# A change to a kernel

A Trainium2 kernel in Tile. Each change is traced through the code before it is run; then its result is given, and at the end why.

## The reference

~~~python
import math
import jax, jax.numpy as jnp
from jax import lax
import numpy as np
D_MODEL = 1024
BATCH = 1
SEQ = 512
DEPTH = 1
PLE_DIM = 256
HEAD_DIM = 64
A_Q_HEADS = 8
A_KV_HEADS = 2
A_GROUP = A_Q_HEADS // A_KV_HEADS
A_WINDOW = 128
B_HEADS = 8
B_PATTERNS = ((128, 1), (512, 4), (2048, 16))
N_HEADS_TOTAL = A_Q_HEADS + B_HEADS
A_Q = A_Q_HEADS * HEAD_DIM
A_KV = A_KV_HEADS * HEAD_DIM
B_W = B_HEADS * HEAD_DIM
D_IN = A_Q + 2 * A_KV + 3 * B_W
D_MIX = A_Q + B_W
D_FF = 2816
NUM_BUCKETS = 32
MAX_DISTANCE = 2048
BLOCK = 128
EPS = 1e-6
NEG_INF = -1e30
kernel_name = "hymba_swa_sink_dilated_macaron_layer"
def rms_norm(x, g):
    xf = x.astype(jnp.float32)
    y = xf * lax.rsqrt(jnp.mean(xf * xf, axis=-1, keepdims=True) + EPS)
    return (y * g.astype(jnp.float32)).astype(x.dtype)
def swiglu(x, w_gu, w_down):
    g, u = jnp.split(x @ w_gu, 2, axis=-1)
    return (jax.nn.silu(g) * u) @ w_down
def t5_bucket(dist):
    max_exact = NUM_BUCKETS // 2
    n = jnp.maximum(dist, 0)
    nf = jnp.maximum(n, 1).astype(jnp.float32)
    large = max_exact + (jnp.log(nf / max_exact) / math.log(MAX_DISTANCE / max_exact)
                         * (NUM_BUCKETS - max_exact)).astype(jnp.int32)
    large = jnp.minimum(large, NUM_BUCKETS - 1)
    return jnp.where(n < max_exact, n, large)
def banded_attention(q, k, v, rel_bias, max_dist, stride):
    n, L, hkv, grp, dh = q.shape
    bq = math.gcd(L, BLOCK)
    nb = L // bq
    nk = bq + max_dist
    pad = ((0, 0), (max_dist, 0), (0, 0), (0, 0))
    k_pad = jnp.pad(k, pad)
    v_pad = jnp.pad(v, pad)
    key_idx = jnp.arange(nb)[:, None] * bq + jnp.arange(nk)[None, :]
    kb = k_pad[:, key_idx]
    vb = v_pad[:, key_idx]
    qb = q.reshape(n, nb, bq, hkv, grp, dh)
    logits = jnp.einsum('nbqhgd,nbkhd->nbhgqk', qb, kb,
                        preferred_element_type=jnp.float32) * (dh ** -0.5)
    rel = jnp.arange(bq)[:, None] + max_dist - jnp.arange(nk)[None, :]
    bias = rel_bias[t5_bucket(rel * stride)].astype(jnp.float32)
    bias = bias.reshape(bq, nk, hkv, grp).transpose(2, 3, 0, 1)
    in_band = (rel >= 0) & (rel <= max_dist)
    key_pos = key_idx - max_dist
    valid = in_band[None] & (key_pos >= 0)[:, None, :]
    logits = jnp.where(valid[None, :, None, None], logits + bias, NEG_INF)
    m = jnp.max(logits, axis=-1)
    pr = jnp.exp(logits - m[..., None])
    s = jnp.sum(pr, axis=-1)
    o = jnp.einsum('nbhgqk,nbkhd->nbqhgd', pr, vb.astype(jnp.float32))
    o = o.reshape(n, L, hkv, grp, dh)
    m = m.transpose(0, 1, 4, 2, 3).reshape(n, L, hkv, grp)
    s = s.transpose(0, 1, 4, 2, 3).reshape(n, L, hkv, grp)
    return o, m, s
def to_classes(t, r):
    b, s = t.shape[:2]
    rest = t.shape[2:]
    t = jnp.moveaxis(t.reshape((b, s // r, r) + rest), 2, 1)
    return t.reshape((b * r, s // r) + rest)
def from_classes(t, b, r):
    n, L = t.shape[:2]
    rest = t.shape[2:]
    t = jnp.moveaxis(t.reshape((b, r, L) + rest), 1, 2)
    return t.reshape((b, L * r) + rest)
def sink_swa_gqa(q_a, k_a, v_a, sinks, rel_bias_a):
    b, s, _ = q_a.shape
    q = q_a.reshape(b, s, A_KV_HEADS, A_GROUP, HEAD_DIM)
    k = k_a.reshape(b, s, A_KV_HEADS, HEAD_DIM)
    v = v_a.reshape(b, s, A_KV_HEADS, HEAD_DIM)
    o, m, den = banded_attention(q, k, v, rel_bias_a, A_WINDOW - 1, 1)
    sink = sinks.reshape(A_KV_HEADS, A_GROUP).astype(jnp.float32)
    m_all = jnp.maximum(m, sink)
    scale = jnp.exp(m - m_all)
    total = den * scale + jnp.exp(sink - m_all)
    o = o * (scale / total)[..., None]
    return o.reshape(b, s, A_Q)
def dilated_mixture(q_b, k_b, v_b, rel_bias_b):
    b, s, _ = q_b.shape
    q = q_b.reshape(b, s, B_HEADS, 1, HEAD_DIM)
    k = k_b.reshape(b, s, B_HEADS, HEAD_DIM)
    v = v_b.reshape(b, s, B_HEADS, HEAD_DIM)
    outs, maxes, dens = [], [], []
    for window, dil in B_PATTERNS:
        o, m, den = banded_attention(to_classes(q, dil), to_classes(k, dil), to_classes(v, dil),
                                     rel_bias_b, window // dil, dil)
        outs.append(from_classes(o, b, dil))
        maxes.append(from_classes(m, b, dil))
        dens.append(from_classes(den, b, dil))
    m_stack = jnp.stack(maxes)
    m_all = jnp.max(m_stack, axis=0)
    w = jnp.exp(m_stack - m_all)
    num = jnp.sum(w[..., None] * jnp.stack(outs), axis=0)
    den_all = jnp.sum(w * jnp.stack(dens), axis=0)
    return (num / den_all[..., None]).reshape(b, s, B_W)
def setup_inputs(seed: int = 0) -> dict:
    key = jax.random.key(seed)
    ks = jax.random.split(key, 24)
    f32 = jnp.float32
    def w(k, shape, fan_in):
        return jax.random.normal(k, shape, f32) * (fan_in ** -0.5)
    def gain(k, shape):
        return 1.0 + 0.05 * jax.random.normal(k, shape, f32)
    def small(k, shape, scale=0.02):
        return scale * jax.random.normal(k, shape, f32)
    D = D_MODEL
    return {
        "x": jax.random.normal(ks[0], (BATCH, SEQ, D), f32),
        "p": jax.random.normal(ks[1], (DEPTH, BATCH, SEQ, PLE_DIM), f32),
        "rel_bias": small(ks[2], (NUM_BUCKETS, N_HEADS_TOTAL), 0.5),
        "ffn1_pre_g": gain(ks[3], (DEPTH, D)),
        "ffn1_w_gu": w(ks[4], (DEPTH, D, 2 * D_FF), D),
        "ffn1_w_down": w(ks[5], (DEPTH, D_FF, D), D_FF),
        "ffn1_post_g": gain(ks[6], (DEPTH, D)),
        "attn_pre_g": gain(ks[7], (DEPTH, D)),
        "w_in": w(ks[8], (DEPTH, D, D_IN), D),
        "b_in": small(ks[9], (DEPTH, D_IN)),
        "sinks": small(ks[10], (DEPTH, A_Q_HEADS), 0.5),
        "w_out": w(ks[11], (DEPTH, D_MIX, D), D_MIX),
        "b_out": small(ks[12], (DEPTH, D)),
        "attn_post_g": gain(ks[13], (DEPTH, D)),
        "ffn2_pre_g": gain(ks[14], (DEPTH, D)),
        "ffn2_w_gu": w(ks[15], (DEPTH, D, 2 * D_FF), D),
        "ffn2_w_down": w(ks[16], (DEPTH, D_FF, D), D_FF),
        "ffn2_post_g": gain(ks[17], (DEPTH, D)),
        "ple_pre_g": gain(ks[18], (DEPTH, D)),
        "w_ple_gate": w(ks[19], (DEPTH, D, D), D),
        "w_ple_proj": w(ks[20], (DEPTH, PLE_DIM, D), PLE_DIM),
        "ple_post_g": gain(ks[21], (DEPTH, D)),
    }
def reference(x, p, rel_bias, ffn1_pre_g, ffn1_w_gu, ffn1_w_down, ffn1_post_g,
              attn_pre_g, w_in, b_in, sinks, w_out, b_out, attn_post_g,
              ffn2_pre_g, ffn2_w_gu, ffn2_w_down, ffn2_post_g,
              ple_pre_g, w_ple_gate, w_ple_proj, ple_post_g):
    h = x
    splits = [A_Q, A_Q + A_KV, A_Q + 2 * A_KV, A_Q + 2 * A_KV + B_W, A_Q + 2 * A_KV + 2 * B_W]
    for i in range(DEPTH):
        f = swiglu(rms_norm(h, ffn1_pre_g[i]), ffn1_w_gu[i], ffn1_w_down[i])
        h = h + 0.5 * rms_norm(f, ffn1_post_g[i])
        z = rms_norm(h, attn_pre_g[i]) @ w_in[i] + b_in[i]
        q_a, k_a, v_a, q_b, k_b, v_b = jnp.split(z, splits, axis=-1)
        out_a = sink_swa_gqa(q_a, k_a, v_a, sinks[i], rel_bias[:, :A_Q_HEADS])
        out_b = dilated_mixture(q_b, k_b, v_b, rel_bias[:, A_Q_HEADS:])
        mix = jnp.concatenate([out_a, out_b], axis=-1).astype(x.dtype)
        att = mix @ w_out[i] + b_out[i]
        h = h + rms_norm(att, attn_post_g[i])
        f = swiglu(rms_norm(h, ffn2_pre_g[i]), ffn2_w_gu[i], ffn2_w_down[i])
        h = h + 0.5 * rms_norm(f, ffn2_post_g[i])
        gate = jax.nn.sigmoid(rms_norm(h, ple_pre_g[i]) @ w_ple_gate[i])
        e = p[i] @ w_ple_proj[i]
        h = h + rms_norm(gate * e, ple_post_g[i])
    return h
_drawn_inputs = setup_inputs
def setup_inputs(seed=0):
    import zlib
    import numpy as np
    out = dict(_drawn_inputs(seed))
    spreads = {}
    factors = {'sinks': 8.0,
     'ffn2_pre_g': 2.912,
     'ffn2_post_g': 4.168,
     'ple_pre_g': 19.184,
     'ple_post_g': 3.035}
    for name, (base, spread) in spreads.items():
        noise = np.random.default_rng([zlib.crc32(name.encode()), seed]).standard_normal(out[name].shape)
        drawn = base * np.exp(spread * noise) if base else spread * noise
        out[name] = __import__('jax').numpy.asarray(drawn.astype(out[name].dtype))
    for name, factor in factors.items():
        out[name] = (out[name] * factor).astype(out[name].dtype)
    return out
~~~

## The kernel

This version passes the check below. Parts that the changes do not touch are left out, as marked.

~~~python
import math
from contextlib import ExitStack
import numpy as np
import concourse.bass as bass
import concourse.tile as tile
from concourse import mybir
from concourse.masks import make_identity
from concourse._compat import with_exitstack
F32 = mybir.dt.float32
F32R = mybir.dt.float32r
AF = mybir.ActivationFunctionType
ALU = mybir.AluOpType
S, D, FF, DIN = 512, 1024, 2816, 2304
P, NT, NK, NFF = 128, 4, 8, 22
EPS = 1e-6
MASKED = -8e30
# ... lines 17 to 24 left out
def bias_constants():
    b = _buckets(512)
    out = []
    for n, far in ((640, 511), (384, 255)):
        pick = np.zeros((32, n), np.float32)
        add = np.full((8, n), MASKED, np.float32)
        for r in range(n):
# ... lines 32 to 36 left out
            if c:
                pick[b[d], r] = 8.0
                add[:, r] = 8.0 * math.log(c)
        out += [pick, add]
    return out
@with_exitstack
def hybrid_layer(ctx: ExitStack, tc: tile.TileContext, x, p, rel_bias, ffn1_pre_g, ffn1_w_gu, ffn1_w_down,
# ... lines 44 to 48 left out
    psp = ctx.enter_context(tc.tile_pool(name="ps", bufs=1, space=bass.MemoryType.PSUM))
# ... lines 50 to 54 left out
    PS = psp.tile([P, 8, 512], F32, name="banks", tag="banks")
    XH = sb([P, NK, 512], F32R, "xh")
    XL = sb([P, NK, 512], F32R, "xl")
    HB = sb([P, 2, NFF, 512], F32R, "hb")
    WR = sb([P, 8, 1024], F32R, "wr")
    RAW = sb([P, 3, 1024], F32, "raw")
    FB = sb([P, 7 * 1024], F32, "fb")
    BC = sb([P, 3, 1024], F32, "bc")
    ident = sb([P, P], F32, "ident")
    bfeat = sb([P, 18], F32, "bfeat")
# ... lines 65 to 75 left out
    def mm(o, l, r, start, stop):
        nc.tensor.matmul(o, l, r, start=start, stop=stop)
    def f32(a):
        return a.bitcast(F32)
    def ht(u):
        return (HB[:, 0, 2 * u:2 * u + 2, :].rearrange("p a b -> p (a b)"),
                HB[:, 1, 2 * u:2 * u + 2, :].rearrange("p a b -> p (a b)"))
    ring = [(WR[:, 2 * i, :], WR[:, 2 * i + 1, :]) for i in range(4)]
    W = {}
    state = {"raw": 0, "lo": nc.vector}
    def source(key):
        kind, i = key[0], key[1]
        if kind in ("g1", "u1", "g2", "u2"):
            w = ffn1_w_gu if kind[1] == "1" else ffn2_w_gu
            off = (FF if kind[0] == "u" else 0) + i * P
            return dram(w, off, [[2 * FF, P], [P * 2 * FF, NK], [1, P]])
        if kind == "z":
            return dram(w_in, i * P, [[DIN, P], [P * DIN, NK], [1, P]])
        if kind == "vb":
            return dram(w_in, 2 * i * P * DIN + VB_COL, [[DIN, P], [P * DIN, 2], [1, 512]])
        w = {"d1": ffn1_w_down, "d2": ffn2_w_down, "o": w_out, "gate": w_ple_gate, "ple": w_ple_proj}[kind]
        return dram(w, i * P * D, [[D, P], [1, D]])
    def prep(key, slot):
        hi, lo = slot
        raw = RAW[:, state["raw"] % 3, :]
        state["raw"] += 1
        src = source(key)
        dst = raw
        if key[0] in ("g1", "u1", "g2", "u2", "z"):
            dst = raw.rearrange("p (k c) -> p k c", k=NK)
        elif key[0] == "vb":
            dst = raw.rearrange("p (k c) -> p k c", k=2)
        nc.sync.dma_start(dst, src)
        nc.scalar.copy(hi, raw)
        state["lo"].tensor_tensor(lo, raw, f32(hi), op=ALU.subtract)
        W[key] = slot
    todo = []
    free = list(ring)
    retired = []
    def pump():
        while todo and free:
            prep(todo.pop(0), free.pop(0))
    def release(key):
        slot = W.pop(key)
        if not any(slot is r for r in retired):
            free.append(slot)
        pump()
    def kview(slot, k):
        return slot[0][:, k * P:(k + 1) * P], slot[1][:, k * P:(k + 1) * P]
    def wstat(o, slot, k, cols, start, stop):
        wh, wl = kview(slot, k)
        mm(o, wh, XH[:, k, cols], start, False)
        mm(o, wh, XL[:, k, cols], False, False)
        mm(o, wl, XH[:, k, cols], False, stop)
    def xstat(outs, ah, al, wh, wl, start, stop):
        n = len(outs)
        for i in range(n):
            mm(outs[i], ah, wh[:, i * 512:(i + 1) * 512], start, False)
        for i in range(n):
            mm(outs[i], ah, wl[:, i * 512:(i + 1) * 512], False, False)
        for i in range(n):
            mm(outs[i], al, wh[:, i * 512:(i + 1) * 512], False, stop)
    def slot2(i):
        return PS[:, 2 * i:2 * i + 2, :]
    def flat(a):
        return a.rearrange("p a b -> p (a b)")
    cnt = {"h": 0, "x": 0, "s": 0}
    def buf(kind):
        i = cnt[kind]
        cnt[kind] += 1
        base = {"x": 0, "h": 3}[kind] + i % 3
        return FB[:, base * 1024:(base + 1) * 1024]
    def col():
        i = cnt["s"] % 32
        cnt["s"] += 1
        return small[:, i:i + 1]
    def rstd(src, junk, half):
        ms, r = col(), col()
        nc.scalar.activation(junk, src, AF.Square, scale=1.0 / (16.0 if half else 32.0), accum_out=ms)
        nc.gpsimd.tensor_scalar(ms, ms, 4 * EPS if half else EPS, None, op0=ALU.add)
        nc.gpsimd.tensor_tensor(r, ms, neghalf, op=ALU.pow)
        return r
    def load_h(t, src=None):
        h = buf("h")
# ... lines 160 to 173 stand in the diff
    def transpose_x(t, xs, slot):
# ... lines 175 to 184 stand in the diff
    def gu_half(ffn, ff, slot, cols):
        ps = slot2(slot)
        for i, kind in enumerate("gu"):
# ... lines 188 to 193 stand in the diff
        nc.scalar.activation(sg, ps[:, 0, :], AF.Silu)
        nc.vector.tensor_tensor(sg, sg, ps[:, 1, :], op=ALU.mult)
        nc.scalar.copy(HB[:, 0, ff, :], sg)
        nc.vector.tensor_tensor(HB[:, 1, ff, :], sg, f32(HB[:, 0, ff, :]), op=ALU.subtract)
    def gu_slot(ff):
        return {0: 0, 1: 2, 2: 3}.get(ff, (ff + 2) % 4)
    def down_part(ffn, t, k, slot, w):
        cols = slice(t * P, (t + 1) * P)
        ps = slot2(slot)
        xstat([ps[:, 0, :], ps[:, 1, :]], HB[:, 0, k, cols], HB[:, 1, k, cols], w[0], w[1], k == 0, k == NFF - 1)
    halfA, halfB, full = slice(0, 256), slice(256, 512), slice(0, 512)
    HEAD_FF = 3
    todo += [("ple", 0), ("ple", 1)]
# ... lines 207 to 222 stand in the diff
        for t in range(NT):
# ... lines 224 to 229 stand in the diff
    for _ in range(2):
        prep(todo.pop(0), free.pop(0))
    xts.append(load_h(2, x))
    xss[2] = pre(2, xts[2], g_pre, buf("x"))
    xts.append(load_h(3, x))
    for t in range(NT):
        ps = slot2(t)
        for k in range(2):
            c = slice(k * 512 + t * P, k * 512 + (t + 1) * P)
            w = W[("ple", k)]
            xstat([ps[:, 0, :], ps[:, 1, :]], pT[0][:, c], pT[1][:, c], w[0], w[1], k == 0, k == 1)
# ... lines 241 to 246 stand in the diff
    def ffn(n, wait_tr, after_first, extra_slots):
# ... lines 248 to 269 stand in the diff
                down_part(n, t, k, t, W[("d" + n, k)])
            release(("d" + n, k))
# ... lines 272 to 277 stand in the diff
                    release(("d" + n, k))
            finish(t)
    rb, br = FB[0:32, 4096:4112], FB[0:18, 4224:4352]
    tabs = [(640, pick_b, add_b, 8, tbb, 5120), (384, pick_a, add_a, 0, tba, 3072)]
    def tables_load():
        nc.sync.dma_start(rb, rel_bias)
        for n, pick, add, h0, dst, base in tabs:
            nc.sync.dma_start(FB[0:32, base:base + n], pick)
            nc.sync.dma_start(FB[0:8, base + 640 if n == 384 else 4352:(base + 640 if n == 384 else 4352) + n], add)
        nc.sync.dma_start(br, b_in.rearrange("(f c) -> f c", c=P))
        nc.sync.dma_start(psink, dram(sinks, 0, [[0, P], [1, 8]]))
        nc.vector.tensor_scalar(nsink, psink, -1.0, None, op0=ALU.mult)
    def tables(slot, slot_after):
        ps = slot2(slot)
        nc.tensor.transpose(PS[:, 2 * slot_after, 0:18], br, ident[:18, :18])
        nc.vector.tensor_copy(bfeat, PS[:, 2 * slot_after, 0:18])
        for n, pick, add, h0, dst, base in tabs:
            pk, ab = FB[0:32, base:base + n], (base + 640 if n == 384 else 4352)
            ad = FB[0:8, ab:ab + n]
            for c in range(0, n, 512):
                w = min(512, n - c)
                o = ps[0:8, 0, 0:w] if w == 512 else (ps[0:8, 1, 0:w] if w == 128 else ps[0:8, 1, 128:128 + w])
                mm(o, rb[:, h0:h0 + 8], pk[:, c:c + w], True, True)
# ... lines 301 to 311 stand in the diff
        nc.scalar.activation(spare, neghalf, func)
    def first_extra():
        table_of(AF.Exp)
        free.extend([ht(0), ht(1)])
        retired.extend([free[-1], free[-2]])
        pump()
# ... lines 318 to 340 stand in the diff
            w = W[("vb", k // 2)]
# ... lines 342 to 347 stand in the diff
        rv = raw.rearrange("p (h c) -> p h c", c=64)
        vt = vtile(t)
# ... lines 350 to 359 stand in the diff
    g_pre = bcast(1, ffn2_pre_g)
    MH, ML = HB[:, 0, 6:14, :], HB[:, 1, 6:14, :]
    VAT = HB[:, 0, 4:6, :].rearrange("p a (b g s c) -> p (a b) g s c", b=2, g=2, s=2)
    qslot = [ht(9)[0], ht(9)[1]]
    kslot = [ht(7), ht(8)]
    pt_b = [(ht(10)[0], ht(10)[1]), ht(5), ht(6)]
    ptb2 = [HB[:, 1, 4, :], HB[:, 1, 5, :]]
    def heads(a):
        return a.rearrange("p (h c) -> p h c", h=2)
    def tab(s):
        if s >= 4:
            return FB[:, 6144 + (s % 2) * 512:6656 + (s % 2) * 512]
        return FB[:, 6144:7168] if s % 2 == 0 else FB[:, 5120:6144]
    def pa(s, j):
        base = (s % 2) * 4096 + j * 896
        return FB[:, base:base + 896]
    def load_tab(s):
        if s < 4:
            nc.sync.dma_start(tab(s).rearrange("p (h c) -> p h c", h=2),
                              dram(tbb, 2 * s * P * 640 + 127, [[639, P], [P * 640, 2], [1, 512]]))
        else:
            nc.sync.dma_start(tab(s).rearrange("p (h c) -> p h c", h=2),
                              dram(tba, 2 * (s - 4) * P * 384 + 127, [[383, P], [P * 384, 2], [1, 256]]))
    def z_mm(f, bank, k0, k1):
        for k in range(k0, k1):
# ... lines 385 to 406 stand in the diff
        return raw
    def va_transpose(raw, bank):
        for t in range(NT):
            nc.tensor.transpose(PS[:, bank, t * P:(t + 1) * P], raw[:, t * P:(t + 1) * P], ident)
        v = PS[:, bank, :].rearrange("p (t g c) -> p t g c", t=4, g=2)
        nc.scalar.copy(VAT[:, :, :, 0, :], v)
        nc.vector.tensor_tensor(VAT[:, :, :, 1, :], v, f32(VAT[:, :, :, 0, :]), op=ALU.subtract)
    OFFB = [0, 128, 384, 768]
    stat = {}
    def stats(n):
        i = cnt.setdefault("st", 0)
        cnt["st"] += 1
        return small[:, 32 + (i % 8) * 4:32 + (i % 8) * 4 + n]
    def qk_b(s, j):
        q, kh, kl = heads(qslot[s % 2])[:, j, :], heads(kslot[s % 2][0])[:, j, :], heads(kslot[s % 2][1])[:, j, :]
        Pm = FB[:, j * 1280:(j + 1) * 1280]
        tb = tab(s)[:, j * 512:(j + 1) * 512]
        nm, rs = stats(4), stats(4)
        for i in range(NT):
            w = max(256, (i + 1) * P)
            o = (PS[:, 3, 0:256], PS[:, 3, 256:512], PS[:, 4, 0:384], PS[:, 5, :])[i]
            qi = q[:, i * P:(i + 1) * P]
            mm(o, qi, kh[:, :w], True, False)
            mm(o, qi, kl[:, :w], False, True)
        for i in range(NT):
            o = (PS[:, 3, 0:256], PS[:, 3, 256:512], PS[:, 4, 0:384], PS[:, 5, :])[i]
            n = (i + 1) * P
            pi = Pm[:, OFFB[i]:OFFB[i] + n]
            nc.vector.tensor_tensor_reduce(out=pi, in0=o[:, :n], in1=tb[:, 384 - i * P:512], scale=-0.125,
                                           scalar=3.0e38, op0=ALU.add, op1=ALU.min, accum_out=nm[:, i:i + 1])
            nc.scalar.activation(pi, pi, AF.Exp, bias=nm[:, i:i + 1], scale=-1.0, accum_out=rs[:, i:i + 1])
        nc.vector.reciprocal(rs, rs)
        for i in range(NT):
            pi = Pm[:, OFFB[i]:OFFB[i] + (i + 1) * P]
            nc.vector.tensor_scalar(pi, pi, rs[:, i:i + 1], None, op0=ALU.mult)
    def tr_b(s, j):
        Pm = FB[:, j * 1280:(j + 1) * 1280]
# ... lines 444 to 460 stand in the diff
        h = 2 * s + j
        o = PS[:, 2, :]
        parts = [(0, hi, 0, 512, 0), (1, hi, 512, 384, 128), (2, bh, 0, 256, 256), (3, hi, 896, 128, 384)]
        n = 0
        for kb, t, c, w, oc in parts:
            v = vtile(kb)[:, h, :, :].rearrange("p s c -> p (s c)")
# ... lines 467 to 482 stand in the diff
        h = 2 * (s - 4) + j
        q, kh, kl = heads(qslot[s % 2])[:, j, :], heads(kslot[0][0])[:, g, :], heads(kslot[0][1])[:, g, :]
        Pm = pa(s, j)
        tb = tab(s)[:, j * 256:(j + 1) * 256]
        nm, rs = stats(4), stats(4)
        es = stats(4)
        def sview(i):
            return PS[:, 4 + i // 2, (i % 2) * 256:(i % 2 + 1) * 256]
        for i in range(NT):
            k0 = max(0, i - 1) * P
            qi = q[:, i * P:(i + 1) * P]
            mm(sview(i), qi, kh[:, k0:k0 + 256], True, False)
            mm(sview(i), qi, kl[:, k0:k0 + 256], False, True)
        for i in range(NT):
            n = 128 if i == 0 else 256
            c = 0 if i == 0 else i * 256 - 128
            pi = Pm[:, c:c + n]
            nc.vector.tensor_tensor_reduce(out=pi, in0=sview(i)[:, :n], in1=tb[:, 256 - n:256], scale=-0.125,
                                           scalar=nsink[:, h:h + 1], op0=ALU.add, op1=ALU.min,
                                           accum_out=nm[:, i:i + 1])
            nc.scalar.activation(pi, pi, AF.Exp, bias=nm[:, i:i + 1], scale=-1.0, accum_out=rs[:, i:i + 1])
        nc.scalar.activation(es, nm, AF.Exp, bias=psink[:, h:h + 1])
        nc.vector.tensor_tensor(rs, rs, es, op=ALU.add)
        nc.vector.reciprocal(rs, rs)
        for i in range(NT):
            n = 128 if i == 0 else 256
            c = 0 if i == 0 else i * 256 - 128
            pi = Pm[:, c:c + n]
            nc.vector.tensor_scalar(pi, pi, rs[:, i:i + 1], None, op0=ALU.mult)
    PTA = [ht(10), ht(8)]
    def tr_a(s, n):
        blks = range(0, 4) if n == 0 else range(4, 7)
        for b in blks:
            for j in range(2):
                c = (b - blks[0]) * 256 + j * P
                nc.tensor.transpose(PS[:, 6 + c // 512, c % 512:c % 512 + P], pa(s, j)[:, b * P:(b + 1) * P], ident)
# ... lines 519 to 526 stand in the diff
            o = PS[:, 2 + i // 2, (i % 2) * 256:(i % 2 + 1) * 256]
            v = VAT[:, kb, g, :, :].rearrange("p s c -> p (s c)")
            hi, lo = PTA[0] if n < 4 else PTA[1]
            c = (n % 4) * 256
# ... lines 531 to 545 stand in the diff
        ps = slot2(wslot[t])
        cols = slice(t * P, (t + 1) * P)
        w = W[("o", order[m][1])]
        xstat([ps[:, 0, :], ps[:, 1, :]], MH[:, m, cols], ML[:, m, cols], w[0], w[1], m == 0, m == 7)
    def q_at(s, f):
        return lambda b: q_evac(s, f, b)
# ... lines 552 to 579 stand in the diff
    for n, (s, j) in enumerate(heads_b):
        qk_b(s, j)
        if j == 1 and s < 2:
            load_tab(s + 2)
        if n >= 2:
            pv_b(*heads_b[n - 2], pts.pop(n - 2))
        fill()
        if n >= 1:
            pts[n - 1] = tr_b(*heads_b[n - 1])
        fill()
    load_tab(4)
    load_tab(5)
    for s in range(4, 8):
# ... lines 593 to 602 stand in the diff
        if s > 4:
            tr_a(s - 1, 1)
# ... lines 605 to 619 stand in the diff
    fill()
    pv_a(7)
    fill()
# ... lines 623 to 629 stand in the diff
        ps = flat(slot2(wslot[t]))
        a = buf("x")
        nc.vector.tensor_tensor(a, ps, b_o, op=ALU.add)
        h = post(t, a, g_post, False, a, ps)
        store_h(t, h)
        xss[t] = pre(t, h, g_pre, a)
# ... lines 636 to 646 stand in the diff
        out_post(t)
    def tr_second(t):
        if t >= 2:
            transpose_x(t, xss.pop(t), wslot[t])
    ffn("2", tr_second, lambda: None, ring_more)
    g_post = bcast(0, ffn2_post_g)
    g_pre = bcast(1, ple_pre_g)
    def last_extra():
        table_of(AF.Sigmoid)
        free.extend([ht(0), ht(1)])
        retired.extend([free[-1], free[-2]])
        pump()
        for k in range(6):
            prep(("gate", k), ht(2 + k))
        todo.extend([("gate", 6), ("gate", 7)])
    xss = {}
    hts = {}
    def finish2(t):
        y = buf("x")
# ... lines 666 to 681 stand in the diff
        parts = [slice(0, 512), slice(512, 1024)] if t < NT - 1 else [slice(0, 512), slice(512, 768), slice(768, 1024)]
        sums = []
        for n, c in enumerate(parts):
            for k in range(NK):
# ... lines 686 to 692 stand in the diff
            nc.scalar.activation(ps[:, c], y[:, c], AF.Square, scale=1.0 / 32.0, accum_out=ms)
            nc.vector.tensor_tensor(y[:, c], y[:, c], g_ple[:, c], op=ALU.mult)
            if n == 0:
                nc.gpsimd.tensor_scalar(ms, ms, EPS, None, op0=ALU.add)
            else:
                nc.gpsimd.tensor_tensor(ms, ms, sums[-1], op=ALU.add)
            sums.append(ms)
        r = col()
        nc.gpsimd.tensor_tensor(r, sums[-1], neghalf, op=ALU.pow)
        for c in (slice(0, 512), slice(512, 1024)):
            nc.vector.scalar_tensor_tensor(h[:, c], y[:, c], r, h[:, c], op0=ALU.mult, op1=ALU.add)
            nc.sync.dma_start(out[t * P:(t + 1) * P, c], h[:, c])
_INS = ['x', 'p', 'rel_bias', 'ffn1_pre_g', 'ffn1_w_gu', 'ffn1_w_down', 'ffn1_post_g', 'attn_pre_g', 'w_in', 'b_in',
        'sinks', 'w_out', 'b_out', 'attn_post_g', 'ffn2_pre_g', 'ffn2_w_gu', 'ffn2_w_down', 'ffn2_post_g',
        'ple_pre_g', 'w_ple_gate', 'w_ple_proj', 'ple_post_g']
def build(nc, shapes):
    args, arrays = [], {}
    for name, a in shapes:
# ... lines 711 to 717 stand in the diff
    import concourse.bacc as bacc
    from concourse.bass_utils import run_bass_kernel_spmd
    named = []
    for name in _INS:
        a = np.ascontiguousarray(inputs[name])
        if name == 'p':
            a = a.reshape(S, 256)
        elif name != 'rel_bias':
            a = a.reshape(a.shape[1:])
        named.append((name, np.ascontiguousarray(a)))
    named += list(zip(('pick_b', 'add_b', 'pick_a', 'add_a'), bias_constants()))
    nc = bacc.Bacc("TRN2", target_bir_lowering=False, num_devices=1)
    arrays = build(nc, named)
    r = run_bass_kernel_spmd(nc, [arrays], core_ids=[0])
    return r.results[0]["out_0_dram"].reshape(1, S, D)
~~~

## The check

Each version is built for the chip and then run in the instruction-level simulator with its race detector on. The run must end, and the outputs must be finite and agree with the reference within bounds. A version can fail by a data race, a semaphore race, a deadlock, NaN or inf, wrong values, a read of memory that it has not written, or a refusal by the build. The simulator fills memory that was never written with NaN and refuses most reads of bytes that still belong to an earlier tile. Tile gives a tile its slot at its first write; tiles of one tag take their slots in the order in which the code first writes them, while other ready work may be reordered; a deadlock over slots is found when the kernel is built. The race detector takes semaphore waits and drains, with what follows from them, as order. Queue order serves between TensorE's matmuls and transposes, except in the row-tile case below; on another engine it does not order a compute instruction's write after an earlier compute instruction's read, whatever the distance. It also counts as data races, when nothing orders them, two engines on one PSUM bank and 32-partition quadrant, reads included; two matmuls from different row tiles of one tiling mode into one bank and quadrant; and two Pool instructions in which different Q7 cores both read or both write the same 16 partitions, the cores being counted from each operand's start partition. A wait on an engine's compute instruction covers its earlier compute instructions. Most reads of SBUF or PSUM bytes last written under another tensor's name are refused, padding included.

## Change 1, to the kernel above

~~~diff
--- before.py
+++ after.py
@@ -160,14 +160,16 @@
         nc.sync.dma_start(h, (hd if src is None else src)[t * P:(t + 1) * P, :])
         return h
     def pre(t, h, gain, xs):
-        r = rstd(h, xs, False)
-        nc.vector.scalar_tensor_tensor(xs, h, r, gain, op0=ALU.mult, op1=ALU.mult)
+        with tc.high_priority():
+            r = rstd(h, xs, False)
+            nc.vector.scalar_tensor_tensor(xs, h, r, gain, op0=ALU.mult, op1=ALU.mult)
         return xs
     def post(t, f, gain, half, y, junk):
         h = load_h(t, x if state.get("first") else None)
-        r = rstd(f, junk, half)
-        nc.vector.tensor_tensor(y, f, gain, op=ALU.mult)
-        nc.vector.scalar_tensor_tensor(h, y, r, h, op0=ALU.mult, op1=ALU.add)
+        with tc.high_priority():
+            r = rstd(f, junk, half)
+            nc.vector.tensor_tensor(y, f, gain, op=ALU.mult)
+            nc.vector.scalar_tensor_tensor(h, y, r, h, op0=ALU.mult, op1=ALU.add)
         return h
     def store_h(t, h):
         nc.sync.dma_start(hd[t * P:(t + 1) * P, :], h)
@@ -175,10 +177,13 @@
         ps = slot2(slot)
         for k in range(NK):
             nc.tensor.transpose(ps[:, k // 4, (k % 4) * P:(k % 4 + 1) * P], xs[:, k * P:(k + 1) * P], ident)
-        v = flat(ps).rearrange("p (k c) -> p k c", k=NK)
         cols = slice(t * P, (t + 1) * P)
-        nc.scalar.copy(XH[:, :, cols], v)
-        nc.vector.tensor_tensor(XL[:, :, cols], v, f32(XH[:, :, cols]), op=ALU.subtract)
+        with tc.high_priority():
+            for i in range(2):
+                v = ps[:, i, :].rearrange("p (k c) -> p k c", k=4)
+                xh, xl = XH[:, 4 * i:4 * i + 4, cols], XL[:, 4 * i:4 * i + 4, cols]
+                nc.scalar.copy(xh, v)
+                nc.vector.tensor_tensor(xl, v, f32(xh), op=ALU.subtract)
     def bcast(i, vec, n=1024, off=0):
         nc.sync.dma_start(BC[:, i, :n], dram(vec, off, [[0, P], [1, n]]))
         return BC[:, i, :n]
@@ -188,6 +193,8 @@
             w = W[(kind + ffn, ff)]
             for k in range(NK):
                 wstat(ps[:, i, cols], w, k, cols, k == 0, k == NK - 1)
+            if i == 0 and cols.stop == 512:
+                release(("g" + ffn, ff))
     def gu_evac(ffn, ff, slot):
         ps = slot2(slot)
         sg = FB[:, 6144 + (ff % 2) * 512:6144 + (ff % 2 + 1) * 512]
@@ -207,16 +214,11 @@
     def gu_list(ffn):
         return [(kind + ffn, ff) for ff in range(NFF) for kind in "gu"]
     todo += gu_list("1") + [("d1", k) for k in range(NFF)]
-    ring_more = [ht(7), ht(8), ht(9)]
-    free.extend(ring_more)
+    ring_more = [(ht(7), 11), (ht(8), 13), (ht(9), 15), (ht(10), 17)]
+    free.extend(a for a, _ in ring_more[:3])
     praw = FB[:, 6144:7168].rearrange("p (t c) -> p t c", t=NT)
     nc.sync.dma_start(praw, p.rearrange("(t q) c -> q t c", q=P))
     state["first"] = True
-    for _ in range(2):
-        prep(todo.pop(0), free.pop(0))
-    xts = [load_h(0, x)]
-    g_pre = bcast(1, ffn1_pre_g)
-    xts.append(load_h(1, x))
     pT = ht(10)
     ps = slot2(3)
     for kk in range(2):
@@ -224,6 +226,11 @@
             nc.tensor.transpose(ps[:, kk, t * P:(t + 1) * P], praw[:, t, kk * P:(kk + 1) * P], ident)
     nc.scalar.copy(pT[0], flat(ps))
     nc.vector.tensor_tensor(pT[1], flat(ps), f32(pT[0]), op=ALU.subtract)
+    for _ in range(2):
+        prep(todo.pop(0), free.pop(0))
+    xts = [load_h(0, x)]
+    g_pre = bcast(1, ffn1_pre_g)
+    xts.append(load_h(1, x))
     xss = {}
     for t in range(2):
         xss[t] = pre(t, xts[t], g_pre, buf("x"))
@@ -241,6 +248,11 @@
         ev = (BC[:, 0, :], BC[:, 2, :])[t % 2]
         nc.scalar.copy(ev, flat(ps))
         nc.sync.dma_start(ed[t * P:(t + 1) * P, :], ev)
+        if t in (1, 2):
+            transpose_x(t - 1, xss.pop(t - 1), t - 1)
+            if t == 1:
+                xss[3] = pre(3, xts[3], g_pre, buf("x"))
+    free.append(ring_more[3][0])
     pump()
     release(("ple", 0))
     release(("ple", 1))
@@ -248,22 +260,21 @@
         wait_tr(0)
         wait_tr(1)
         for ff in range(HEAD_FF):
-            if ff == 2:
-                wait_tr(2)
             gu_half(n, ff, gu_slot(ff), halfA)
-        wait_tr(3)
+            if ff < 2:
+                wait_tr(2 + ff)
         for ff in range(NFF):
             s = gu_slot(ff)
-            if ff == 8:
-                retired.extend(extra_slots)
-                free[:] = [f for f in free if not any(f is e for e in extra_slots)]
+            for slot, until in extra_slots:
+                if ff == until:
+                    retired.append(slot)
+                    free[:] = [a for a in free if a is not slot]
             gu_half(n, ff, s, halfB if ff < HEAD_FF else full)
             gu_evac(n, ff, s)
-            release(("g" + n, ff))
             release(("u" + n, ff))
             if ff == 6:
                 after_first()
-    def down(n, extra, finish):
+    def down(n, extra, finish, between):
         last = NFF - M_LAST
         for k in range(last):
             for t in range(NT):
@@ -272,6 +283,8 @@
         extra()
         for t in range(NT):
             for k in range(last, NFF):
+                if k == NFF - 2 and t >= 2:
+                    between(t)
                 down_part(n, t, k, t, W[("d" + n, k)])
             if t == NT - 1:
                 for k in range(last, NFF):
@@ -301,11 +314,11 @@
                 nc.vector.tensor_tensor(ad[:, c:c + w], ad[:, c:c + w], o, op=ALU.add)
             nc.sync.dma_start(dst, bass.AP(tensor=ad.tensor, offset=ad.offset, ap=[ad.ap[0], [0, P], [1, n]]))
     def tr_first(t):
+        if t >= 2:
+            transpose_x(t, xss.pop(t), 1)
         if t == 3:
-            xss[3] = pre(3, xts[3], g_pre, buf("x"))
             tables_load()
-        transpose_x(t, xss.pop(t), (0, 1, 1, 1)[t])
-    ffn("1", tr_first, lambda: tables(gu_slot(7), gu_slot(8)), ring_more)
+    ffn("1", tr_first, lambda: tables(gu_slot(8), gu_slot(9)), ring_more)
     g_post = bcast(0, ffn1_post_g)
     g_pre = bcast(1, attn_pre_g)
     def table_of(func):
@@ -318,23 +331,28 @@
         for j in range(4):
             prep(("vb", j), ht(4 + j))
         todo.extend([("z", f) for f in (QB, KB, QB + 1, KB + 1, QB + 2, KB + 2, QB + 3, KB + 3, KA, VA, 0, 1, 2, 3)])
-        todo.extend([("o", f) for f in (4, 5, 6, 7)])
+        todo.extend([("o", f) for f in (6, 7, 0, 1)])
     xss = {}
     def finish1(t):
         y = buf("x")
         h = post(t, flat(slot2(t)), g_post, True, y, y)
         store_h(t, h)
         xss[t] = pre(t, h, g_pre, y)
-        if t >= 2:
-            transpose_x(t - 2, xss.pop(t - 2), t - 2)
-    down("1", first_extra, finish1)
+    def between_parts(t):
+        transpose_x(t - 2, xss.pop(t - 2), t - 2)
+    down("1", first_extra, finish1, between_parts)
     state["first"] = False
     state["lo"] = nc.gpsimd
+    def first(fn):
+        def run(*a):
+            with tc.high_priority():
+                return fn(*a)
+        return run
     bvb = bcast(2, b_in, 512, VB_COL)
     VV = HB[:, :, 0:4, :]
     def vtile(t):
         return HB[:, t % 2, 2 * (t // 2):2 * (t // 2) + 2, :].rearrange("p a (h s c) -> p (a h) s c", s=2, c=64)
-    def v_b(t):
+    def v_b(t, mid=None):
         o = PS[:, 2 * t, :]
         cols = slice(t * P, (t + 1) * P)
         for k in range(NK):
@@ -342,6 +360,11 @@
             c = slice((k % 2) * 512, (k % 2 + 1) * 512)
             mm(o, XH[:, k, cols], w[0][:, c], k == 0, False)
             mm(o, XH[:, k, cols], w[1][:, c], False, False)
+        if mid:
+            mid()
+        for k in range(NK):
+            w = W[("vb", k // 2)]
+            c = slice((k % 2) * 512, (k % 2 + 1) * 512)
             mm(o, XL[:, k, cols], w[0][:, c], False, k == NK - 1)
         raw = FB[:, 2560 + (t % 2) * 2048:2560 + (t % 2) * 2048 + 512] if False else FB[:, 2560:3072]
         nc.vector.tensor_tensor(raw, o, bvb, op=ALU.add)
@@ -350,10 +373,8 @@
         nc.scalar.copy(vt[:, :, 0, :], rv)
         nc.vector.tensor_tensor(vt[:, :, 1, :], rv, f32(vt[:, :, 0, :]), op=ALU.subtract)
     v_b(0)
-    v_b(1)
-    transpose_x(2, xss.pop(2), 2)
-    v_b(2)
-    transpose_x(3, xss.pop(3), 3)
+    v_b(1, lambda: transpose_x(2, xss.pop(2), 2))
+    v_b(2, lambda: transpose_x(3, xss.pop(3), 3))
     v_b(3)
     W.pop(("vb", 0)), W.pop(("vb", 1)), W.pop(("vb", 2)), W.pop(("vb", 3))
     g_post = bcast(0, attn_post_g)
@@ -385,22 +406,27 @@
             wstat(PS[:, bank, :], W[("z", f)], k, full, k == 0, k == NK - 1)
         if k1 == NK:
             release(("z", f))
+    OWN = [slice(0, 64), slice(64, 128)]
+    @first
     def q_evac(s, f, bank):
         q = heads(qslot[s % 2])
         for j in range(2):
-            own, other = slice(j * 64, j * 64 + 64), slice(64 - j * 64, 128 - j * 64)
-            nc.scalar.activation(q[own, j, :], PS[own, bank, :], AF.Identity, bias=bfeat[own, f:f + 1])
-            nc.vector.scalar_tensor_tensor(q[other, j, :], PS[own, bank, :], bfeat[own, f:f + 1],
-                                           f32(q[own, j, :]), op0=ALU.add, op1=ALU.subtract)
+            nc.scalar.activation(q[OWN[j], j, :], PS[OWN[j], bank, :], AF.Identity, bias=bfeat[OWN[j], f:f + 1])
+        for j in range(2):
+            nc.vector.scalar_tensor_tensor(q[OWN[1 - j], j, :], PS[OWN[j], bank, :], bfeat[OWN[j], f:f + 1],
+                                           f32(q[OWN[j], j, :]), op0=ALU.add, op1=ALU.subtract)
+    @first
     def k_evac(slot, f, bank):
         kh, kl = heads(slot[0]), heads(slot[1])
         for j in range(2):
-            own, other = slice(j * 64, j * 64 + 64), slice(64 - j * 64, 128 - j * 64)
-            nc.scalar.activation(kh[own, j, :], PS[own, bank, :], AF.Identity, bias=bfeat[own, f:f + 1])
-            nc.vector.scalar_tensor_tensor(kl[own, j, :], PS[own, bank, :], bfeat[own, f:f + 1],
-                                           f32(kh[own, j, :]), op0=ALU.add, op1=ALU.subtract)
-            for kk in (kh, kl):
-                nc.sync.dma_start(f32(kk[other, j, :]), f32(kk[own, j, :]))
+            nc.scalar.activation(kh[OWN[j], j, :], PS[OWN[j], bank, :], AF.Identity, bias=bfeat[OWN[j], f:f + 1])
+        for j in range(2):
+            nc.vector.scalar_tensor_tensor(kl[OWN[j], j, :], PS[OWN[j], bank, :], bfeat[OWN[j], f:f + 1],
+                                           f32(kh[OWN[j], j, :]), op0=ALU.add, op1=ALU.subtract)
+        for kk in (kh, kl):
+            for j in range(2):
+                nc.sync.dma_start(f32(kk[OWN[1 - j], j, :]), f32(kk[OWN[j], j, :]))
+    @first
     def va_evac(bank):
         raw = FB[:, 3072:3584]
         nc.scalar.activation(raw, PS[:, bank, :], AF.Identity, bias=bfeat[:, VA:VA + 1])
@@ -444,17 +470,13 @@
         def blk(i, kb):
             return Pm[:, OFFB[i] + kb * P:OFFB[i] + (kb + 1) * P]
         hi, lo = pt_b[(2 * s + j) % 3]
-        for kb, bank, base in ((0, 6, 0), (1, 7, -128), (3, 7, 0), (2, 3, -256)):
+        for kb, bank, base in ((2, 2, -256), (0, 6, 0), (1, 7, -128), (3, 7, 0)):
             for i in range(kb, NT):
                 c = base + i * P
                 nc.tensor.transpose(PS[:, bank, c:c + P], blk(i, kb), ident)
-        a = flat(PS[:, 6:8, :])
-        nc.scalar.copy(hi, a)
-        nc.vector.tensor_tensor(lo, a, f32(hi), op=ALU.subtract)
-        b = PS[:, 3, 0:256]
         bh, bl = ptb2[0][:, (j % 2) * 256:(j % 2 + 1) * 256], ptb2[1][:, (j % 2) * 256:(j % 2 + 1) * 256]
-        nc.scalar.copy(bh, b)
-        nc.vector.tensor_tensor(bl, b, f32(bh), op=ALU.subtract)
+        split(PS[:, 2, 0:256], bh, bl)
+        split(flat(PS[:, 6:8, :]), hi, lo)
         return hi, lo, bh, bl
     def pv_b(s, j, pt):
         hi, lo, bh, bl = pt
@@ -467,16 +489,24 @@
             for src in ((hi, lo) if kb != 2 else (bh, bl)):
                 mm(o[:, oc:oc + w], v, src[:, c:c + w], n == 0, n == 7)
                 n += 1
+        b_evac(s, j, o)
+    @first
+    def b_evac(s, j, o):
         tmp = FB[0:64, 3072 + j * 1024:3072 + j * 1024 + 512]
         raw = FB[j * 64:(j + 1) * 64, 2560:3072]
         nc.scalar.copy(tmp, o[64:128, :])
         nc.vector.tensor_tensor(raw, o[0:64, :], tmp, op=ALU.add)
         if j == 1:
             mix_split(s)
+    @first
     def mix_split(s):
         raw = FB[:, 2560:3072]
         nc.scalar.copy(MH[:, s, :], raw)
         nc.vector.tensor_tensor(ML[:, s, :], raw, f32(MH[:, s, :]), op=ALU.subtract)
+    @first
+    def split(v, hi, lo):
+        nc.scalar.copy(hi, v)
+        nc.vector.tensor_tensor(lo, v, f32(hi), op=ALU.subtract)
     BLK = [(0, 0), (1, 0), (1, 1), (2, 1), (2, 2), (3, 2), (3, 3)]
     def qk_a(s, j):
         g = (s - 4) // 2
@@ -519,8 +549,7 @@
         w = len(blks) * 256
         v = flat(PS[:, 6:8, :])[:, :w]
         hi, lo = PTA[n][0][:, :w], PTA[n][1][:, :w]
-        nc.scalar.copy(hi, v)
-        nc.vector.tensor_tensor(lo, v, f32(hi), op=ALU.subtract)
+        split(v, hi, lo)
     def pv_a(s):
         g = (s - 4) // 2
         for n, (i, kb) in enumerate(BLK):
@@ -531,15 +560,23 @@
             first = kb == max(0, i - 1)
             mm(o, v, hi[:, c:c + 256], first, False)
             mm(o, v, lo[:, c:c + 256], False, kb == i)
-        ov = flat(PS[:, 2:4, :])
-        tmp = FB[0:64, 3072:4096]
-        nc.scalar.copy(tmp, ov[64:128, :])
-        for j in range(2):
-            def pick(a):
-                return a.rearrange("p (i h c) -> p i h c", i=4, h=2)[:, :, j, :]
-            raw = FB[j * 64:(j + 1) * 64, 2560:3072].rearrange("p (i c) -> p i c", i=4)
-            nc.vector.tensor_tensor(raw, pick(ov[0:64, :]), pick(tmp), op=ALU.add)
-        mix_split(s)
+        a_evac(s, 2 if s == 7 else 1)
+    @first
+    def a_evac(s, parts):
+        n = 4 // parts
+        for q in range(parts):
+            ov = flat(PS[:, 2:4, :])[:, q * n * 256:(q + 1) * n * 256]
+            tmp = FB[0:64, 3072 + q * n * 256:3072 + (q + 1) * n * 256]
+            cols = slice(q * n * P, (q + 1) * n * P)
+            raw = FB[:, 2560:3072][:, cols]
+            nc.scalar.copy(tmp, ov[64:128, :])
+            for j in range(2):
+                def pick(a):
+                    return a.rearrange("p (i h c) -> p i h c", i=n, h=2)[:, :, j, :]
+                nc.vector.tensor_tensor(raw[OWN[j], :].rearrange("p (i c) -> p i c", i=n), pick(ov[0:64, :]),
+                                        pick(tmp), op=ALU.add)
+            nc.scalar.copy(MH[:, s, cols], raw)
+            nc.vector.tensor_tensor(ML[:, s, cols], raw, f32(MH[:, s, cols]), op=ALU.subtract)
     wslot = [0, 2, 3, 1]
     order = [(m, 4 + m) for m in range(4)] + [(m, m - 4) for m in range(4, 8)]
     def out_part(t, m):
@@ -552,28 +589,32 @@
     def k_at(slot, f):
         return lambda b: k_evac(slot, f, b)
     def va_all(bank):
-        va_transpose(va_evac(bank), bank)
+        raw = va_evac(bank)
+        return lambda: va_transpose(raw, bank)
     units = []
     for s in range(4):
         units += [(KB + s, k_at(kslot[s % 2], KB + s)), (QB + s, q_at(s, QB + s))]
     units += [(KA, k_at(kslot[0], KA)), (0, q_at(4, 0)), (VA, va_all), (1, q_at(5, 1)), (2, q_at(6, 2)), (3, q_at(7, 3))]
     def filling():
+        late = None
         for n, (f, ev) in enumerate(units):
             z_mm(f, n % 2, 0, 4)
+            if late:
+                late()
             yield
             z_mm(f, n % 2, 4, 8)
-            ev(n % 2)
+            late = ev(n % 2)
             yield
-        for t, m in ([(0, m) for m in range(6)] + [(1, m) for m in range(6)]):
+        for n, (t, m) in enumerate([(0, m) for m in range(6)] + [(1, m) for m in range(6)] + [(0, 6), (1, 6)]):
             out_part(t, m)
-            if m % 2:
+            if n % 2 and n != 11:
                 yield
     fills = filling()
     def fill():
         next(fills, None)
     load_tab(0)
     load_tab(1)
-    for _ in range(6):
+    for _ in range(7):
         fill()
     heads_b = [(s, j) for s in range(4) for j in range(2)]
     pts = {}
@@ -593,10 +634,11 @@
         qk_a(s, 0)
         if s == 4:
             pv_b(*heads_b[6], pts.pop(6))
-            pts[7] = tr_b(*heads_b[7])
         else:
             tr_a(s - 1, 0)
         fill()
+        if s == 4:
+            pts[7] = tr_b(*heads_b[7])
         qk_a(s, 1)
         if s < 6:
             load_tab(s + 2)
@@ -605,15 +647,14 @@
         fill()
         if s == 4:
             pv_b(*heads_b[7], pts.pop(7))
-            prep(("o", 0), ht(0))
-            prep(("o", 1), ht(1))
+            prep(("o", 4), ht(0))
+            prep(("o", 5), ht(1))
         else:
             pv_a(s - 1)
-    ring_more = [ht(7), ht(9), ht(8), ht(10)]
-    prep(("o", 2), ring_more[0])
-    prep(("o", 3), ring_more[1])
+    ring_more = [(ht(7), 11), (ht(9), 15), (ht(8), 13), (ht(10), 17)]
+    prep(("o", 2), ring_more[0][0])
+    prep(("o", 3), ring_more[1][0])
     b_o = bcast(2, b_out)
-    fill()
     tr_a(7, 0)
     fill()
     tr_a(7, 1)
@@ -623,7 +664,7 @@
     table_of(AF.Silu)
     state["lo"] = nc.vector
     todo.extend(gu_list("2") + [("d2", k) for k in range(NFF)])
-    free.extend(ring_more[2:])
+    free.extend(a for a, _ in ring_more[2:])
     pump()
     xss = {}
     def out_post(t):
@@ -636,11 +677,11 @@
         if t >= 2:
             transpose_x(t - 2, xss.pop(t - 2), wslot[t - 2])
     for t in range(NT):
-        for m in range(6 if t < 2 else 0, 8):
+        for m in range(7 if t < 2 else 0, 8):
             out_part(t, m)
             if t == NT - 1:
                 f = order[m][1]
-                if f >= 2:
+                if f not in (4, 5):
                     release(("o", f))
                 else:
                     W.pop(("o", f))
@@ -666,16 +707,12 @@
         h = post(t, flat(slot2(t)), g_post, True, y, y)
         store_h(t, h)
         xss[t] = pre(t, h, g_pre, y)
-        if t >= 2:
-            transpose_x(t - 2, xss.pop(t - 2), t - 2)
-    down("2", last_extra, finish2)
+    down("2", last_extra, finish2, between_parts)
     g_ple = bcast(2, ple_post_g)
     es = [FB[:, 6144:7168], RAW[:, 0, :], RAW[:, 1, :], RAW[:, 2, :]]
     for t in range(NT):
         nc.sync.dma_start(es[t], ed[t * P:(t + 1) * P, :])
     for t in range(NT):
-        if t in (1, 2):
-            transpose_x(t + 1, xss.pop(t + 1), t + 1)
         ps = flat(slot2(t))
         cols = slice(t * P, (t + 1) * P)
         y, h = buf("x"), load_h(t)
@@ -686,7 +723,10 @@
                 wh, wl = W[("gate", k)]
                 mm(ps[:, c], XH[:, k, cols], wh[:, c], k == 0, False)
                 mm(ps[:, c], XH[:, k, cols], wl[:, c], False, False)
-                mm(ps[:, c], XL[:, k, cols], wh[:, c], False, k == NK - 1)
+            if t in (1, 2) and n == 1:
+                transpose_x(t + 1, xss.pop(t + 1), t + 1)
+            for k in range(NK):
+                mm(ps[:, c], XL[:, k, cols], W[("gate", k)][0][:, c], False, k == NK - 1)
             nc.scalar.activation(y[:, c], ps[:, c], AF.Sigmoid)
             nc.vector.tensor_tensor(y[:, c], y[:, c], es[t][:, c], op=ALU.mult)
             ms = col()
@@ -711,7 +751,7 @@
         args.append(nc.dram_tensor(f"in_{name}_dram", a.shape, mybir.dt.from_np(a.dtype), kind="ExternalInput").ap())
         arrays[f"in_{name}_dram"] = a
     args.append(nc.dram_tensor("out_0_dram", (S, D), F32, kind="ExternalOutput").ap())
-    with tile.TileContext(nc) as tc:
+    with tile.TileContext(nc, schedule_with_timeline_sim=True) as tc:
         hybrid_layer(tc, *args)
     return arrays
 def kernel(**inputs):
~~~

### Trace

1. Hunks in order.
 - `pre`, `post`: bodies go under `tc.high_priority()`.
 - `transpose_x`: evacuates one bank at a time, XH/XL chunks 0–3 then 4–7.
 - `gu_half`: releases the g weight once its columns end at 512.
 - `ring_more`: pairs of slot and retire index, with ht(10) added. The first preps and loads move below the pT code.
 - Ple loop: transposes of x0 and x1, and `pre(3)`, move in.
 - `ffn`: `wait_tr(2)` and `wait_tr(3)` follow halves 0 and 1; slots retire one by one.
 - `down`: `between(t)` at k == 20.
 - `tr_first`: slot 1 for t ≥ 2; the tables use slots of ff 8 and 9.
 - Todo for "o" is now 6, 7, 0, 1. `v_b` gets `mid`. The q/k evacuations are reordered.
 - `tr_b`: block row 2 goes to bank 2 instead of 3. New helpers `b_evac`, `split`, `a_evac`.
 - `filling`: late V transpose, extra m = 6 parts; seven fills up front.
 - `finish2` loses its transposes to `between_parts`. In the gate loop the transpose of t+1 moves from the top of t to inside n == 1, and the XL matmuls come last.
 - `build`: a scheduling keyword. The printed lines do not show how the builder treats it.

2. Weight ring in `ffn`. Start: four ring slots plus ht(7..9) is seven. ple 0, 1 and g0, u0 take four; `free.append(ring_more[3][0])` leaves four free, so `pump()` loads g1, u1, g2, u2, and the ple releases load g3, u3. Can a retired HB slot still hold a weight when `gu_evac` overwrites it? At the start of ff = 11, eight slots hold keys up to ff 14; ht(7) is HB rows 14 and 15, and row 14 is written by `gu_evac(14)` after `gu_half(14)` has read both weights. At 13, 15 and 17 the window shrinks to at most 16, 18 and 19, against rows 16, 18 and 20. The identity test `a is not slot` sees the same tuples. No overlap.

3. pT is ht(10). Its last reader is the ple loop, and the append stands after that loop, so the new weight follows those reads in program order and Tile derives the wait.

4. Ple loop. x0 sits in x buffer 0, x1 in 1, x2 in 2. At t = 1, `transpose_x(0, ..., 0)` precedes `xss[3] = pre(3, ..., buf("x"))`, which takes buffer 3 % 3 = 0. Banks 0 and 1 were already copied out by t = 0's `nc.scalar.copy(ev, flat(ps))`. xts[3] is in h buffer 0 (FB 3072:4096) and is now read before `tables_load` touches that region.

5. Head of `ffn`. Halves use slots 0, 2, 3 and cover tokens 0–255. In ffn 1, both transposes use slot 1. In ffn 2, `wslot[2]` = 3 is used before `gu_half(2)` writes slot 3, and `wslot[3]` = 1 is idle. The tables at ff = 6 use slots 2 and 3, whose ff 4 and 5 results are evacuated. Clear.

6. `between(t)` at t = 2, 3 transposes x0, x1 into slots 0, 1, after `finish(0)` and `finish(1)`. M_LAST is on a left-out line; at least 2 is needed. x buffers in `finish1` are counts 4..7, that is 1, 2, 0, 1: x0's buffer 1 is reused only by `finish(3)`, after `between(2)`. `v_b` writes raw at FB 2560:3072, in buffer 2 (x1, already transposed); x2 is in buffer 0 and x3 in buffer 1. `mid` in `v_b(1)` writes banks 4 and 5 while the open group is bank 2. In `v_b(2)` it writes 6 and 7 against bank 4. Nothing is lost.

7. Fill numbering. Unit i runs in fills 2i+1 and 2i+2. VA is i = 10: `va_evac` in fill 22, its transpose in fill 23. Does `b_evac`, with tmp at FB 3072:3584 for j = 0, destroy raw between them? Seven initial fills plus two per head put fill 22 and 23 in n = 7, with only `tr_b` between them, which writes no FB. `pv_b(5)` comes before. Raw survives.
 The query slots: fill 20 writes qslot[0] after `qk_b(2,1)` at n = 5; fill 24 writes qslot[1] after n = 7; fills 26 and 28 follow `qk_a(4,1)` and `qk_a(5,1)`.

8. Out parts. Fills 24–31 fall in the s loop, 32, 33, 34 after it. Fill 29 needs o4, o5, prepped at s = 4. Fill 32 opens t = 1 on banks 4 and 5, after the last `qk_a`. Fill 34 runs (1,4), (1,5), (0,6), (1,6); MH[6] was written by `pv_a(6)` and o2 is loaded. The final loop starts at m = 7 for t < 2. o4, o5 in ht(0), ht(1) are popped, not freed: consistent.

9. `tr_b` on bank 2 alternates with `pv_b` in program order; each is evacuated before the next. `a_evac` for s = 7 splits 1024 columns into two of 512 with raw columns 0:256 and 256:512; the layout agrees with i = 2, h = 2, c = 128. The local `first` inside `pv_a` does not affect the decorator.

10. Gate loop. Are xss[2] and xss[3] still whole when their transposes now run? Counting `buf("x")`: start 0–3, `finish1` 4–7, `out_post` 8–11, `finish2` 12–15. So xss[2] has count 14, buffer 2 (FB 2048:3072), and xss[3] has count 15, buffer 0. In the gate loop `y, h = buf("x"), load_h(t)` gives t = 0 count 16, buffer 1; t = 1 count 17, buffer 2; t = 2 count 18, buffer 0.
 Thus y at t = 1 is the very memory of xss[2]. Before the change the transpose stood above the first write of y. Now, at t = 1, n = 0: `nc.scalar.activation(y[:, c], ps[:, c], AF.Sigmoid)` writes FB 2048:2560, followed by the products with es and `g_ple`. Only at n = 1 does `transpose_x(t + 1, xss.pop(t + 1), t + 1)` read `xs[:, k * P:(k + 1) * P]`; k = 0..3 are exactly FB 2048:2560.
 Tile orders the read after those writes, as the program says, so this is no race: the transposes take the gated products of token block 1 instead of the normalized rows of block 2. XH and XL chunks 0–3 for tokens 256–383 are wrong.

11. At t = 2 the same happens: y is buffer 0, which holds xss[3], and n = 0 overwrites columns 0:512 before its transpose at n = 1. Tokens 384–511 go wrong too. The data is finite and written under the same tile, so neither NaN nor an ownership refusal follows. Half of the contraction of the gate is foreign data, the gate's pre-norm gain is scaled by 19.184, and the product is normalized and scaled again, so the error is far from rounding.

12. Weighing: ring, banks and fills close on the printed lines; M_LAST and the scheduling keyword are unseen. The overwrite in the gate loop holds on every schedule. The forecast is a run that ends with finite but wrong outputs for tokens 256–511.

Verdict before the run: it gives wrong values (chance of passing: 4 in 100).

### Result

The version gave wrong values.

~~~text
output 0 (1, 512, 1024): relative error 3.595e-01 (under 2e-2 is asked for); farthest at (0, 509, 442): 0.5988601446151733 for -19.33051872253418
~~~

## Trying a fix

Steps 10 and 11 found this fault. Token 509 of the message lies in block 3, whose `xss[3]` shares x buffer 0 with `y` at t = 2; the relative error 3.595e-01 fits gating from overwritten columns. The transpose must be traced before the first sigmoid writes `y`.

~~~diff
--- before.py
+++ after.py
@@ -724,5 +724,5 @@
                 mm(ps[:, c], XH[:, k, cols], wh[:, c], k == 0, False)
                 mm(ps[:, c], XH[:, k, cols], wl[:, c], False, False)
-            if t in (1, 2) and n == 1:
+            if t in (1, 2) and n == 0:
                 transpose_x(t + 1, xss.pop(t + 1), t + 1)
             for k in range(NK):
~~~

At n == 0 the eight transposes read all of `xss[t + 1]` before the first sigmoid writes `y`, so Tile makes that write wait. They still stand between the XH and XL matmuls. Slot t + 1 holds only the down result that `finish2` has read, and it differs from the banks of the open group, so no sum is lost. No buffer or weight count changes. The remaining risk is a smaller value fault hidden behind the first one. Chance of passing: 92 in 100.

The patched version passed the check.

The run confirms the repair in the simulator; the patched version was not run on a chip. The patch cures the fault: the transposes of `xss[2]` and `xss[3]` read their buffers before the first sigmoid writes `y`. It gives up the later place at `n == 1`, but keeps the transposes between the XH and XL matmuls.

## Why change 1 failed

The rule comes from the code: a read gets what the last write before it in program order left, and Tile's waits keep that order. `buf("x")` only hands out an area; it does not record that `xss` still points there. Before the change the transpose at the top of the iteration preceded each write of `y`, so sharing the buffer was harmless. Every access is ordered, so a chip would compute the same wrong values; not run there.

The trace in hindsight. The forecast was right. Steps 10 and 11 decided it by counting the calls of `buf("x")` up to the gate loop. Step 6 rests on M_LAST, which stands on a left-out line, and step 1 leaves the scheduling keyword open; the failing version's run ended with finite values, so neither stopped this build. The trace named no separate second fault, and the patched version passed with the one moved read.

To carry over. When a read is moved later past writes to a rotating buffer, number every call of the rotation and check that no write between the old and the new place of the read goes to bytes that the read still needs.
